# A change to a kernel

A Trainium2 kernel in Tile. Each change is traced through the code before it is run; then its result is given, and at the end why.

## The inputs

From the reference program:

~~~python
D_MODEL = 1024
BATCH = 1
SEQ = 512
DEPTH = 2
GRID_W = 64
CTX_LEN = 256
HEAD_DIM = 64
ATTN_W = D_MODEL // 2
N_Q_HEADS = ATTN_W // HEAD_DIM
N_KV_HEADS = max(1, N_Q_HEADS // 4)
GQA_GROUP = N_Q_HEADS // N_KV_HEADS
KV_W = N_KV_HEADS * HEAD_DIM
ROPE_AXIS_DIM = HEAD_DIM // 2
ROPE_THETA = 10000.0
Q_BLOCK = 128
FOURIER_W = D_MODEL // 4
FOURIER_GROUPS = 4
FOURIER_GROUP_DIM = FOURIER_W // FOURIER_GROUPS
HYENA_W = D_MODEL - ATTN_W - FOURIER_W
HYENA_BANDS = 16
HYENA_EMB = 1 + 2 * HYENA_BANDS
HYENA_FILTER_W = 64
HYENA_FAST_DECAY = 0.3
HYENA_SLOW_DECAY = 1.5
HYENA_TARGET = 1e-2
MIX_W = ATTN_W + FOURIER_W + HYENA_W
Q0 = 0
K0 = ATTN_W
V0 = K0 + KV_W
F0 = V0 + KV_W
H0 = F0 + FOURIER_W
IN_W = H0 + 3 * HYENA_W
D_FF = int(math.ceil(8 * D_MODEL / 3 / 128)) * 128
NORM_EPS = 1e-6
kernel_name = 'hybrid_attn_fourier_hyena_dit'
~~~

The reference program's inputs, by name, type and shape:

~~~text
x: float32 [1, 512, 1024]
c: float32 [1, 1024]
ctx: float32 [1, 256, 1024]
c_ctx: float32 [1024]
w_mod: float32 [2, 1024, 6144]
b_mod: float32 [2, 6144]
g_pre_mix: float32 [2, 1024]
g_post_mix: float32 [2, 1024]
g_pre_ffn: float32 [2, 1024]
g_post_ffn: float32 [2, 1024]
w_in: float32 [2, 1024, 1792]
g_q: float32 [2, 64]
g_k: float32 [2, 64]
w_fourier: float32 [2, 256, 256]
w_hy_conv: float32 [2, 3, 768]
b_hy_conv: float32 [2, 768]
hy_w1: float32 [2, 33, 64]
hy_b1: float32 [2, 64]
hy_fr1: float32 [2, 64]
hy_w2: float32 [2, 64, 64]
hy_b2: float32 [2, 64]
hy_fr2: float32 [2, 64]
hy_w3: float32 [2, 64, 512]
hy_bias: float32 [2, 256]
w_out: float32 [2, 1024, 1024]
w_up: float32 [2, 1024, 5632]
w_ffn_conv: float32 [2, 3, 5632]
b_ffn_conv: float32 [2, 5632]
w_down: float32 [2, 2816, 1024]
~~~

## The kernel

This version passes the check below. Parts that the changes do not touch are left out, as marked.

~~~python
import math
import concourse.bass as bass
import concourse.tile as tile
from concourse import mybir
from concourse.masks import make_identity
F32 = mybir.dt.float32
F32R = mybir.dt.float32r
I32 = mybir.dt.int32
AF = mybir.ActivationFunctionType
ALU = mybir.AluOpType
AX = mybir.AxisListType
PSUM = bass.MemoryType.PSUM
DRAM = bass.MemoryType.DRAM
P = 128
D = 1024
KD = 8
L = 512
C = 256
HD = 64
NH = 8
NKV = 2
DFF = 2816
MF = DFF // P
# ... lines 24 to 33 left out
    def __init__(self, name, T, idx):
        self.name, self.T, self.NT, self.idx = name, T, T // P, idx
# ... lines 36 to 42 stand in the diff
        self.sb, self.psw, self.psn, self.dr = pools
        self.n = 0
        self.now = 0.0
        self.fillers = []
        self.X = Stream("x", L, 0)
        self.Cx = Stream("c", C, 1)
    def phase(self, s):
        pass
    def add(self, name, gen, lane="mod"):
        self.fillers.append([gen, self.now, name, lane])
    def step(self, f):
        self.phase(f[2])
        try:
            c, w = next(f[0])
        except StopIteration:
            self.fillers.remove(f)
            return
        self.now += c
        f[1] = self.now + w
    def ready(self, skip=None):
        lanes = {skip}
        for f in self.fillers:
            if f[3] not in lanes and f[1] <= self.now:
                return f
            lanes.add(f[3])
    def pump(self, g, skip=None):
        end = self.now + g
# ... lines 70 to 76 stand in the diff
        while any(f[2] == name for f in self.fillers):
# ... lines 78 to 90 stand in the diff
    def tl(self, shape, dt, tag, s=None):
        return self.sb.tile(shape, dt, tag=tag, name=self.nm(s or tag), bufs=BUFS.get(tag, 1))
    def M(self, s, dt=F32R):
        return self.tl([P, 1024], dt, "M", s)
    def T(self, cols, s="t", dt=F32, parts=P):
        return self.tl([P, 512], dt, "T", s)[:parts, :cols]
    def small(self, s, cols, bufs=4, tag=None):
        return self.sb.tile([P, cols], F32, tag=tag or s, bufs=bufs, name=self.nm(s))
    def pw(self):
        return self.psw.tile([P, 1024], F32, tag="w", name=self.nm("pw"))
    def pn(self):
        return self.psn.tile([P, 512], F32, tag="n", name=self.nm("pn"))
    def split(self, hi, lo, src, el=None):
        nc = self.nc
        nc.scalar.copy(hi, src)
        (el or nc.vector).tensor_tensor(lo, src, f32(hi), op=ALU.subtract)
    def load_w(self, src, shape=None):
# ... lines 108 to 110 left out
        h, lo = self.tl(shape, F32R, "Wh"), self.tl(shape, F32R, "Wl")
        self.split(h, lo, r)
        return h, lo
    def mm3(self, ps, l, r, first, last):
        nc = self.nc
        nc.tensor.matmul(ps, l[0], r[0], start=first, stop=False)
        nc.tensor.matmul(ps, l[0], r[1], start=False, stop=False)
        nc.tensor.matmul(ps, l[1], r[0], start=False, stop=last)
# ... lines 119 to 127 left out
        for _ in range(3):
# ... lines 129 to 143 left out
    def consts(self):
        nc, I = self.nc, self.I
# ... lines 146 to 154 left out
        for l in range(2):
            v = t(f"vec{l}", [P, V_N])
            nc.sync.dma_start(v, I["vec"][l])
            self.vec.append(v)
        self.sel = t("sel", [P, 2, P])
        nc.sync.dma_start(self.sel, I["sel"])
        self.bd = t("bd", [P, 2, P])
# ... lines 162 to 172 stand in the diff
                g = j % 4
                nc.tensor.matmul(ps[32 * g : 32 * g + 32, :], self.cpad[:, j, :], w[:, k, :], start=j < 4, stop=j >= 4, skip_group_check=True)
            if q < 3:
                yield 0.44, 1.2
        s = self.T(512, "mods")
# ... lines 178 to 184 stand in the diff
        B = self.small("modB", 16, 2).rearrange("p (k s) -> p k s", s=2)
        for dst, off in ((B, 0), (A, 1)):
# ... lines 187 to 193 stand in the diff
                view = pt.rearrange("p (c g r) -> p c r g", c=4, g=4)[:, :, 0:2, :]
                nc.vector.tensor_reduce(dst[:, 4 * h : 4 * h + 4, :], view, axis=AX.X, op=ALU.add)
                yield 0.44, 0.0
            bias = vec[:, V_BMOD + which * 24 + off * 8 : V_BMOD + which * 24 + off * 8 + 8]
            nc.vector.tensor_tensor(dst, dst, bias.unsqueeze(2).broadcast_to([P, 8, 2]), op=ALU.add)
        g = vec[:, (V_GPF if which else V_GPM) :][:, 0:8].unsqueeze(2).broadcast_to([P, 8, 2])
        nc.vector.scalar_tensor_tensor(A, A, 1.0, g, op0=ALU.add, op1=ALU.mult)
        out[l, which] = (A, B)
    def mod_gate(self, l, which, streams):
        nc, I = self.nc, self.I
        G = [self.M("G", F32) for _ in streams]
        for h in range(2):
            o = []
            yield from self.mod_block(l, which * 6 + 4 + h, o)
            bb = [self.T(512, "bb") for _ in range(2)]
            for e in range(2):
                nc.gpsimd.dma_start(bb[e], I["rows"][l, which * 2 + e, h].partition_broadcast(P))
            for st, g in zip(streams, G):
                ps = self.pn()
                nc.tensor.matmul(ps, self.sel[:, st.idx, :], o[0], start=True, stop=True)
                gh = g[:, h * 512 : (h + 1) * 512]
                nc.vector.tensor_tensor(gh, ps, bb[0], op=ALU.add)
                nc.gpsimd.tensor_tensor(gh, gh, bb[1], op=ALU.mult)
                yield CF512, 0.0
        for st, g in zip(streams, G):
            st.G[which] = g
    def norm_rows(self, st, xt, ss=None):
        st.xn = []
        for t in range(st.NT):
            r = self.rstd_of(ss[t]) if ss else self.row_rstd(xt[t])
            n = self.M("xn", F32)
            self.nc.scalar.activation(n, xt[t], AF.Copy, scale=r)
            st.xn.append(n)
    def norm_cols(self, st, AB):
        nc = self.nc
        T, NT = st.T, st.NT
        A, B = AB
        st.h = []
        kp = 512 // T
        tl = None
        for k in range(KD):
# ... lines 235 to 243 left out
            if k % kp == 0:
                tl = self.M("h").rearrange("p (k e t) -> p k e t", k=kp, e=2)
            hi, lo = tl[:, k % kp, 0, :], tl[:, k % kp, 1, :]
# ... lines 247 to 249 left out
    def proj_acc(self, st, name, l, h, tok_ap, ncol=512):
        acc = [self.pw() for _ in range((st.NT + 1) // 2)]
        for q in range(4):
            hi, lo = self.load_w(self.I[name][l, h, q], [P, 2, 512])
# ... lines 254 to 263 left out
    def par(self, st, a, t):
        half = st.NT // 2
        par, i = t // half, t % half
        return a[:, i * 256 + par : i * 256 + 256 : 2]
    def load_gains(self, l):
        nc, I = self.nc, self.I
        gq = self.tl([P, 4, HD], F32, "gq")
        nc.sync.dma_start(gq, I["gqk"][l].partition_broadcast(P))
        nc.vector.tensor_scalar(gq[:, 0:2], gq[:, 0:2], HD**-0.5, None, op0=ALU.mult)
# ... lines 273 to 285 stand in the diff
        v = lambda s: self.T(nh * HD, s).rearrange("p (h d) -> p h d", d=HD)
        n = v("qn")
        nc.vector.tensor_tensor(n, raw, rstd.unsqueeze(2).broadcast_to([P, nh, HD]), op=ALU.mult)
        if not rope:
            nc.vector.tensor_tensor(n, n, self.gq[:, 2 * e, :].unsqueeze(1).broadcast_to([P, nh, HD]), op=ALU.mult)
            return n
        tab = self.tabs[e]
# ... lines 293 to 302 left out
    def head_sumsq(self, dst, ps, n):
# ... lines 304 to 306 left out
        nc.vector.tensor_reduce(dst, sq.rearrange("p (h d) -> p h d", d=HD), axis=AX.X, op=ALU.add)
    def proj_q(self, l, st):
        nc = self.nc
        yield from self.proj_acc(st, "w_in_t", l, 0, self.nat)
        qraw = [self.M("qraw", F32).rearrange("p (t h d) -> p t h d", t=2, d=HD) for _ in range(st.NT // 2)]
        qss = self.small("qss", st.NT * NH, 1, tag=f"qss{st.name}")
# ... lines 313 to 318 stand in the diff
        yield 0.0, 6.0
        pend = []
        for t in range(st.NT):
            o = self.head_norm_rope(qraw[t // 2][:, t % 2], NH, rstd[:, t * NH : (t + 1) * NH], 0, t, st is self.X)
            qs = self.M("qs").rearrange("p (h e d) -> p h e d", h=NH, e=2)
            for b in range(2):
                hs = slice(4 * b, 4 * b + 4)
                self.split(qs[:, hs, b, :], qs[:, hs, 1 - b, :], o[:, hs])
            yield 0.0, 2.0
            for b in range(2):
                ps = self.pn()
                for h in range(4):
                    nc.tensor.transpose(ps[:, h * P : (h + 1) * P], f32(qs[:, b * 4 + h].rearrange("p e d -> p (e d)")), self.ident)
                m = min(hp, 4)
                for i in range(0, 4, hp):
                    h0 = b * 4 + i
                    nc.scalar.copy(st.Q[h0 // hp][:, h0 % hp : h0 % hp + m, t * P : (t + 1) * P], ps.rearrange("p (h t) -> p h t", t=P)[:, i : i + m, :])
                yield 4 * CTR, 0.0
# ... lines 337 to 340 left out
    def proj_kvf(self, l, st, full):
        nc = self.nc
        yield from self.proj_acc(st, "w_in_t", l, 1, self.par, 512 if full else 256)
        kt0 = 0 if st is self.Cx else 2
        kss = self.small("kss", st.NT * NKV, 1, tag="kss" + st.name)
        kraw = self.T(st.T, "kraw").rearrange("p (t h d) -> p t h d", h=NKV, d=HD)
        if full:
            st.f = [self.M("f").rearrange("p (t e d) -> p t e d", t=2, e=2) for _ in range(st.NT // 2)]
        for t in range(st.NT):
            ps = self.acc[t]
            nc.scalar.copy(kraw[:, t], ps[:, 0:P].rearrange("p (h d) -> p h d", d=HD))
            self.head_sumsq(kss[:, t * NKV : (t + 1) * NKV], ps[:, 0:P], P)
            for h in range(NKV):
                v = self.V_[h][:, kt0 + t]
                self.split(v[:, 0:HD], v[:, HD:P], ps[:, P + h * HD : P + (h + 1) * HD])
# ... lines 356 to 361 stand in the diff
            o = self.head_norm_rope(kraw[:, t], NKV, rstd[:, t * NKV : (t + 1) * NKV], 1, t, st is self.X)
            ks = self.sb.tile([P, NKV, 2, HD], F32R, tag="ks", bufs=2, name=self.nm("ks"))
            self.split(ks[:, :, 0, :], ks[:, :, 1, :], o)
            yield 0.0, 1.5
            ps = self.pn()
# ... lines 367 to 377 left out
        T = dst.shape[1]
        nc.scalar.activation(dst, ps, AF.Identity, scale=w1, bias=b)
        nc.vector.scalar_tensor_tensor(dst[:, 1:T], ps[:, 0 : T - 1], w0, dst[:, 1:T], op0=ALU.mult, op1=ALU.add)
        nc.vector.scalar_tensor_tensor(dst[:, 0 : T - 1], ps[:, 1:T], w2, dst[:, 0 : T - 1], op0=ALU.mult, op1=ALU.add)
    def proj_hyena(self, l, st):
        nc = self.nc
        vec = self.vec[l]
        n = 2 if st is self.X else 4
        tl = [self.M("uc", F32).rearrange("p (m t) -> p m t", m=n) for _ in range(4 // n)]
        ap = [t[:, m, :] for t in tl for m in range(n)]
        st.x0, st.u = ap[0:2], ap[2:4]
        for m in (2, 4, 3, 5, 0, 1):
            w = self.load_w(self.I["w_in_c"][l, m], [P, KD, P])
            ps = self.pn()[:, : st.T]
            for k in range(KD):
                self.mm3(ps, (w[0][:, k, :], w[1][:, k, :]), st.h[k], k == 0, k == KD - 1)
                if k % 2 and k < KD - 1:
                    yield 6 * C512 * st.T / 512, 0.0
            cw = [vec[:, V_HCW + 6 * j + m : V_HCW + 6 * j + m + 1] for j in range(3)]
            dst = self.T(st.T, "v") if m >= 4 else (st.x0 + st.u)[m]
            self.conv3(dst, ps, *cw, vec[:, V_HCB + m : V_HCB + m + 1])
            if m >= 4:
                nc.gpsimd.tensor_tensor(st.u[m - 4], st.u[m - 4], dst, op=ALU.mult)
            yield 6 * C512 * st.T / 512, 0.0
    def sine(self, ps, b, fr, T):
# ... lines 403 to 405 left out
        nc.vector.tensor_scalar(a, ps, b, fr, op0=ALU.add, op1=ALU.mult)
        nc.vector.tensor_scalar(n, a, 1.0 / TWO_PI, ROUND, op0=ALU.mult, op1=ALU.add)
        nc.vector.tensor_scalar(n, n, -ROUND, None, op0=ALU.add)
        for c in (CW1, CW2, CW3):
            nc.vector.scalar_tensor_tensor(a, n, -c, a, op0=ALU.mult, op1=ALU.add)
# ... lines 411 to 431 stand in the diff
        for j in range(2):
            ps = self.pn()
            nc.tensor.matmul(ps[0:64, : st.T], w, src, start=True, stop=True)
            src = self.sine(ps[0:64, : st.T], hw[:, j : j + 1], hw[:, 2 + j : 3 + j], st.T)
            w = w2
            yield CF512 * st.T / 512, 6.0
        sd = []
        acc = self.T(512, "facc")
        for t in range(st.NT):
            par, i = t // half, t % half
# ... lines 442 to 451 left out
            f = self.half2("fsd")
            nc.gpsimd.tensor_tensor(f[:, 0, :], dec[:, 0:256], dec[:, 256:512], op=ALU.add)
            nc.gpsimd.tensor_tensor(f[:, 1, :], dec[:, 0:256], dec[:, 256:512], op=ALU.subtract)
            q = self.M("sd").rearrange("p (e s d) -> p e s d", e=2, s=2)
# ... lines 456 to 462 stand in the diff
        inv = self.T(256, "finv")
        nc.vector.reciprocal(inv, ps[:, 0:256])
        nc.vector.tensor_scalar(inv, inv, 1.0 / st.T, None, op0=ALU.mult)
        ivb = inv.unsqueeze(1).broadcast_to([P, 2, 256])
        yield CF512, 3.0
        nf = st.NT // 2
        K = []
# ... lines 470 to 476 stand in the diff
            nc.gpsimd.tensor_tensor(Kt[:, :, 0, :], ee, eo, op=ALU.add)
            nc.gpsimd.tensor_tensor(Kt[:, 0, 1, :], ee[:, 0], eo[:, 0], op=ALU.subtract)
            nc.gpsimd.tensor_tensor(Kt[:, 1, 1, :], eo[:, 1], ee[:, 1], op=ALU.subtract)
            if ft == 0:
                pm = self.pn()
                for r in range(half):
                    for e in range(2):
                        nc.tensor.matmul(pm[0:32, 0:256], mats[2][0][:, r, 0:32], sd[r][:, e, 0, :], start=r == 0 and e == 0, stop=r == half - 1 and e == 1)
                mid = self.half2("kmid")[0:1]
                nc.vector.tensor_tensor(mid[:, 0, :], pm[0:1, 0:256], inv[0:1], op=ALU.mult)
                nc.vector.tensor_copy(mid[:, 1, :], eo[0:1, 1, :])
                nc.gpsimd.tensor_scalar(Kt[0:1, 0], Kt[0:1, 0], 0.5, None, op0=ALU.mult)
                nc.gpsimd.tensor_scalar(Kt[0:1, 1], Kt[0:1, 1], 0.0, None, op0=ALU.mult)
                nc.sync.dma_start(keep["mid"], mid)
# ... lines 491 to 503 stand in the diff
        nc = self.nc
        vec = self.vec[l]
# ... lines 506 to 512 stand in the diff
            ps = self.pn()
            for m in range(2):
                nc.tensor.transpose(ps[:, m * P : (m + 1) * P], u[m][:, s0 : s0 + 255 : 2], self.ident)
            if t % 2 == 0:
                q2 = self.M("ut").rearrange("p (t e d) -> p t e d", t=2, e=2)
# ... lines 518 to 540 stand in the diff
            if ft == 0:
# ... lines 542 to 555 stand in the diff
            nc.vector.tensor_tensor(Yt[:, 1], Yt[:, 1], T1[:, 0], op=ALU.add)
            F = U
            nc.vector.tensor_tensor(F[:, 0, 0], Yt[:, 0, 0], Yt[:, 0, 1], op=ALU.add)
            nc.gpsimd.tensor_tensor(F[:, 0, 1], Yt[:, 0, 0], Yt[:, 0, 1], op=ALU.subtract)
            nc.vector.tensor_tensor(F[:, 1, 0], Yt[:, 1, 0], Yt[:, 1, 1], op=ALU.subtract)
            nc.gpsimd.tensor_tensor(F[:, 1, 1], Yt[:, 1, 0], Yt[:, 1, 1], op=ALU.add)
            if ft == 0:
                kc, ks = mid[:, 0, :], mid[:, 1, :]
                a, b = self.half2("uma")[0:1], self.half2("umb")[0:1]
                nc.gpsimd.tensor_tensor(a, cs, kc.unsqueeze(1).broadcast_to([1, 2, 256]), op=ALU.mult)
# ... lines 566 to 591 stand in the diff
        nc.gpsimd.dma_start(w, self.I["w_fourier"][l])
        self.cw = [self.M("cw").rearrange("p (e s d) -> p e s d", e=2, s=2) for _ in range(2)]
        for k in range(2):
            ps = self.pn()
            for s in range(2):
                nc.tensor.matmul(ps[:, s * 256 : (s + 1) * 256], self.bd[:, s, :], w[:, k, :], start=True, stop=True)
            self.split(self.cw[k][:, 0], self.cw[k][:, 1], ps.rearrange("p (s d) -> p s d", s=2))
# ... lines 599 to 614 stand in the diff
        for m in range(2):
            for par in range(2):
                ps = self.pn()
# ... lines 618 to 624 stand in the diff
                yield half * 3 * C512 * st.T / 512, 0.0
        cw = self.cw
        for o in range(2):
            ps = [self.pn(), self.pn()]
            for par in range(2):
                j = 0
                for m in range(2):
                    for s in range(2):
                        self.mm3(ps[par][:, :H], (cw[m][:, 0, s, o * P : (o + 1) * P], cw[m][:, 1, s, o * P : (o + 1) * P]),
                                 (At[m, par][:, 0, s * H : (s + 1) * H], At[m, par][:, 1, s * H : (s + 1) * H]), j == 0, j == 3)
                        j += 1
            od = self.T(H, "od")
            nc.scalar.copy(od, ps[1][:, :H])
            mx = self.mixf(st, 4 + o)
            nc.vector.tensor_tensor(mx[:, :H], ps[0][:, :H], od, op=ALU.add)
            nc.vector.tensor_tensor(mx[:, H:], ps[0][:, :H], od, op=ALU.subtract)
            yield 24 * C256, 0.0
    def scores(self, st, h, t):
# ... lines 643 to 648 left out
        ps = self.pw()
# ... lines 650 to 654 left out
        nm = self.small("nmax", 1, 4)
# ... lines 656 to 658 left out
        st.p[h, t] = p
# ... lines 660 to 671 left out
    def attention(self, st):
        nc = self.nc
        NKT = 6 if st is self.X else 2
        T, NT = st.T, st.NT
        st.p, st.den = {}, {}
# ... lines 677 to 686 left out
        for h in range(NH):
# ... lines 688 to 690 left out
            owed = NT
# ... lines 692 to 720 left out
    def mixf(self, st, k):
        n = 1024 // st.T
        if k // n not in st.mix:
            st.mix[k // n] = self.M("mix", F32).rearrange("p (k t) -> p k t", k=n)
        return st.mix[k // n][:, k % n, :]
    def residual(self, st, t, src, which, ss=None):
        nc = self.nc
# ... lines 728 to 738 stand in the diff
        kp = 512 // T
        st.h = []
        for k in range(KD):
            if k % kp == 0:
                tl = self.M("mx").rearrange("p (k e t) -> p k e t", k=kp, e=2)
            v = tl[:, k % kp]
            self.split(v[:, 0], v[:, 1], self.mixf(st, k))
            st.h.append((v[:, 0], v[:, 1]))
        st.y = [self.M("y", F32) for _ in range(NT)]
# ... lines 748 to 753 left out
        for q in range(4):
            hi, lo = self.load_w(self.I["w_out"][l, 1, q], [P, 2, 512])
# ... lines 756 to 765 left out
    def ffn(self, l, streams):
        nc = self.nc
        vec = self.vec[l]
        G = 2
        for st in streams:
            st.y = [self.M("y", F32) for _ in range(st.NT)]
        both = len(streams) > 1
        X = self.X
        g, gc = {}, {}
        def up(m):
# ... lines 776 to 810 left out
        def down(ms, first):
            w = {k: self.load_w(self.I["w_down"][l, k]) for k in ms}
            for st in streams[::-1]:
                gg = g if st is X else gc
                for t in range(st.NT):
                    ts = slice(t * P, (t + 1) * P)
                    for h in range(2):
                        hs = slice(h * 512, (h + 1) * 512)
                        ps = self.pn()
                        for j, k in enumerate(ms):
                            self.mm3(ps, (gg[k][:, 0, ts], gg[k][:, 1, ts]), (w[k][0][:, hs], w[k][1][:, hs]), j == 0, j == len(ms) - 1)
                        y = st.y[t][:, hs]
                        if first:
                            nc.scalar.copy(y, ps)
# ... lines 825 to 844 stand in the diff
            x = self.M("x", F32)
            self.nc.sync.dma_start(x, src[t])
            r.append(x)
        return r
    def run(self):
        nc, I = self.nc, self.I
        X, Cx = self.X, self.Cx
        self.consts()
        src = {"x": I["x"], "c": I["ctx"]}
# ... lines 854 to 863 stand in the diff
            self.load_gains(l)
            self.alloc_kv()
            Cx.mix, X.mix = {}, {}
            self.go(f"norm_c{l}", self.norm_cols(Cx, AB[l, 0]))
# ... lines 868 to 928 stand in the diff
    with (
        tc.tile_pool(name="sb", bufs=1) as sb,
        tc.tile_pool(name="psw", bufs=2, space=PSUM) as psw,
        tc.tile_pool(name="psn", bufs=4, space=PSUM) as psn,
        tc.tile_pool(name="dr", bufs=1, space=DRAM) as drp,
    ):
        d = lambda n, shape: drp.tile(shape, F32, name=n)
        dr = {n: d("spill_" + n, [T // P, P, D]) for n, T in (("c", C), ("x0", L), ("x1", L), ("x2", L))}
# ... lines 937 to 939 left out
def _hilo(a):
    import numpy as np
    a = np.asarray(a, np.float64)
    f = a.astype(np.float32)
    hi = ((f.view(np.uint32) + np.uint32(0x800)) & np.uint32(0xFFFFF000)).view(np.float32)
    lo = (a - hi.astype(np.float64)).astype(np.float32)
    lo = ((lo.view(np.uint32) + np.uint32(0x800)) & np.uint32(0xFFFFF000)).view(np.float32)
    return hi, lo
def _shape_constants():
    import numpy as np
    c = {}
    for name, T in (("x", L), ("c", C)):
        H = T // 2
        R = H // P
        ev, od, k = 2 * np.arange(H), 2 * np.arange(H) + 1, np.arange(H)
        fwd = []
        for fn in (np.cos, np.sin):
            for n in (ev, od):
                fwd.append(fn(2 * np.pi * ((n[:, None] * k[None, :]) % (2 * T)) / (2 * T)))
        alt = np.where(np.arange(H) % 2 == 0, 1.0, -1.0)
        fwd[2][:, 0] = alt
        fwd[3][:, 0] = alt
# ... lines 962 to 975 stand in the diff
        bands = np.linspace(1e-4, 15, 16, dtype=f)
        ang = f(2.0 * math.pi) * np.arange(T, dtype=f)[:, None] / f(T) * bands[None, :]
        z = np.concatenate([t, np.cos(ang), -np.sin(ang)], -1).astype(f)
        c[f"z_{name}"] = z
        deltas = np.abs(np.linspace(math.log(1e-2) / 1.5, math.log(1e-2) / 0.3, 256, dtype=f))
        dec = np.exp(-t * deltas[None, :]).astype(f)
# ... lines 982 to 989 left out
    col = np.tile(np.arange(64, dtype=f), L // 64)
    inv = f(10000.0) ** (-np.arange(0, 32, 2, dtype=f) / f(32))
    ar, ac = row[:, None] * inv[None, :], col[:, None] * inv[None, :]
    cos = np.concatenate([np.cos(ar), np.cos(ar), np.cos(ac), np.cos(ac)], 1)
    sin = np.concatenate([-np.sin(ar), np.sin(ar), -np.sin(ac), np.sin(ac)], 1)
    perm = np.concatenate([np.arange(0, L, 2), np.arange(1, L, 2)])
# ... lines 996 to 1002 stand in the diff
            sel[32 * g + s, s, :] = 1.0
# ... lines 1004 to 1006 left out
    bd = np.zeros((P, 2, P))
# ... lines 1008 to 1013 left out
def _layout(i):
# ... lines 1015 to 1028 left out
    a["gqk"] = np.stack([i["g_q"], i["g_q"][:, sw], i["g_k"], i["g_k"][:, sw]], 1).reshape(2, 1, 4, HD)
    half = lambda w: w.reshape(2, 4, 2, P, 2, 512).transpose(0, 4, 1, 3, 2, 5)
    a["w_in_t"] = half(i["w_in"][:, :, :1024])
    a["w_in_c"] = i["w_in"][:, :, 1024:].reshape(2, KD, P, 6, P).transpose(0, 3, 2, 1, 4)
    a["w_out"] = half(i["w_out"])
# ... lines 1034 to 1044 stand in the diff
    import concourse.bacc as _bacc
    from concourse.bass_utils import run_bass_kernel_spmd as _run
    nc = _bacc.Bacc("TRN2", target_bir_lowering=False, num_devices=1)
    arrays = {**_layout(inputs), **_shape_constants()}
    I = {n: nc.dram_tensor(n, v.shape, mybir.dt.from_np(v.dtype), kind="ExternalInput").ap() for n, v in arrays.items()}
    out = nc.dram_tensor("out_0", (L // P, P, D), F32, kind="ExternalOutput").ap()
# ... lines 1051 to 1054 left out
~~~

## The check

Each version is built for the chip and then run in the instruction-level simulator with its race detector on. The run must end, and the outputs must be finite and agree with the reference within bounds. A version can fail by a data race, a semaphore race, a deadlock, NaN or inf, wrong values, a read of memory that it has not written, or a refusal by the build. The simulator fills memory that was never written with NaN and refuses most reads of bytes that still belong to an earlier tile. Tile gives a tile its slot at its first write; tiles of one tag take their slots in the order in which the code first writes them, while other ready work may be reordered; a deadlock over slots is found when the kernel is built. The race detector takes semaphore waits and drains, with what follows from them, as order. Queue order serves between TensorE's matmuls and transposes, except in the row-tile case below; on another engine it does not order a compute instruction's write after an earlier compute instruction's read, whatever the distance. It also counts as data races, when nothing orders them, two engines on one PSUM bank and 32-partition quadrant, reads included; two matmuls from different row tiles of one tiling mode into one bank and quadrant; and two Pool instructions in which different Q7 cores both read or both write the same 16 partitions, the cores being counted from each operand's start partition. A wait on an engine's compute instruction covers its earlier compute instructions. Most reads of SBUF or PSUM bytes last written under another tensor's name are refused, padding included.

## Change 1, to the kernel above

~~~diff
--- before.py
+++ after.py
@@ -36,7 +36,7 @@
 def f32(ap):
     return ap.bitcast(F32)
 C512, C256, CTR, CF512 = 0.216, 0.109, 0.109, 0.86
-BUFS = {"M": 25, "T": 6, "L": 4, "Wr": 3, "Wh": 4, "Wl": 4, "Wm": 2, "XR": 2}
+BUFS = {"M": 27, "T": 6, "L": 8, "Wr": 3, "Wh": 4, "Wl": 4, "Wm": 2}
 class Net:
     def __init__(self, tc, I, out, pools):
         self.tc, self.nc, self.I, self.out = tc, tc.nc, I, out
@@ -70,7 +70,15 @@
         while self.now < end:
             f = self.ready(skip)
             if f is None:
-                return
+                heads = {}
+                for f in self.fillers:
+                    heads.setdefault(f[3], f[1])
+                nxt = [v for k, v in heads.items() if k != skip]
+                if not nxt or min(nxt) >= end:
+                    self.now = end
+                    return
+                self.now = min(nxt)
+                continue
             self.step(f)
     def need(self, name):
         lane = [f[3] for f in self.fillers if f[2] == name]
@@ -78,13 +86,25 @@
             f = next(f for f in self.fillers if f[3] == lane[0])
             self.pump(f[1] - self.now, lane[0])
             self.step(f)
-    def go(self, name, gen):
+    def go(self, name, gen, bg=0.0):
         self.phase(name)
+        owed = 0.0
         for c, w in gen:
             self.now += c
             if w > 0:
                 self.pump(w)
                 self.phase(name)
+            owed += c * bg
+            while owed > 0:
+                f = self.ready()
+                if f is None:
+                    break
+                t = self.now
+                self.step(f)
+                owed -= max(self.now - t, 0.05)
+                self.now = t
+                self.phase(name)
+            owed = min(owed, 1.0)
     def nm(self, s):
         self.n += 1
         return f"{s}{self.n}"
@@ -162,11 +182,11 @@
         nc.sync.dma_start(self.bd, I["bd"])
         self.ones = t("ones", [P, P])
         nc.vector.memset(self.ones, 1.0)
-    def mod_block(self, l, b, out):
+    def mod_block(self, l, b, out, tag="Wm"):
         nc, I = self.nc, self.I
         ps = self.pn()
         for q in range(4):
-            w = self.tl([P, 2, 512], F32, "Wm")
+            w = self.tl([P, 2, 512], F32, tag, "wm")
             nc.sync.dma_start(w, I["w_mod"][l, b, q])
             for k in range(2):
                 j = 2 * q + k
@@ -178,7 +198,7 @@
         nc.scalar.copy(s, ps)
         out.append(s)
         yield 0.44, 1.0
-    def mod_chan(self, l, which, out):
+    def mod_chan(self, l, which, out, tag="Wm"):
         nc = self.nc
         vec = self.vec[l]
         A = self.small("modA", 16, 2).rearrange("p (k s) -> p k s", s=2)
@@ -187,7 +207,7 @@
             blk = which * 6 + off * 2
             for h in range(2):
                 o = []
-                yield from self.mod_block(l, blk + h, o)
+                yield from self.mod_block(l, blk + h, o, tag)
                 pt = self.pn()
                 for c in range(4):
                     nc.tensor.transpose(pt[:, c * P : (c + 1) * P], o[0][:, c * P : (c + 1) * P], self.ident)
@@ -273,13 +293,13 @@
         self.gq = gq
     def rope_tables(self):
         nc, I = self.nc, self.I
-        rc = self.tl([P, 2, 2, 4, HD], F32, "L", "rc")
-        nc.gpsimd.dma_start(rc, I["rope"])
         self.tabs = []
         for e in range(2):
+            rc = self.tl([P, 2, 4, HD], F32, "L", "rc")
+            nc.gpsimd.dma_start(rc, I["rope"][e])
             tab = self.sb.tile([P, 2, 4, HD], F32, tag="rtab", bufs=2, name=self.nm("rtab"))
             for s in range(2):
-                nc.gpsimd.tensor_tensor(tab[:, s], rc[:, e, s], self.gq[:, 2 * e + s, :].unsqueeze(1).broadcast_to([P, 4, HD]), op=ALU.mult)
+                nc.gpsimd.tensor_tensor(tab[:, s], rc[:, s], self.gq[:, 2 * e + s, :].unsqueeze(1).broadcast_to([P, 4, HD]), op=ALU.mult)
             self.tabs.append(tab)
     def head_norm_rope(self, raw, nh, rstd, e, t, rope):
         nc = self.nc
@@ -313,6 +333,9 @@
         for t in range(st.NT):
             nc.scalar.copy(qraw[t // 2][:, t % 2], self.acc[t].rearrange("p (h d) -> p h d", d=HD))
             self.head_sumsq(qss[:, t * NH : (t + 1) * NH], self.acc[t], 512)
+        self.add("q" + st.name, self.post_q(st, qraw, qss), "qk")
+    def post_q(self, st, qraw, qss):
+        nc = self.nc
         rstd = self.rsqrt(qss, 1.0 / HD, EPS)
         hp = 1024 // st.T
         st.Q = [self.M("Q").rearrange("p (h t) -> p h t", t=st.T) for _ in range(NH // hp)]
@@ -356,6 +379,9 @@
             if full:
                 fv = st.f[t // 2][:, t % 2]
                 self.split(fv[:, 0, :], fv[:, 1, :], ps[:, 256:512])
+        self.add("k" + st.name, self.post_k(st, kraw, kss, kt0), "qk")
+    def post_k(self, st, kraw, kss, kt0):
+        nc = self.nc
         rstd = self.rsqrt(kss, 1.0 / HD, EPS)
         yield 0.0, 5.0
         for t in range(st.NT):
@@ -411,21 +437,26 @@
         nc.vector.tensor_scalar(a, a, PI_LO, -PI_LO, op0=ALU.min, op1=ALU.max)
         nc.scalar.activation(a, a, AF.Sin)
         return a
-    def dft(self, key, st, which):
-        if st is self.X:
-            t = self.tl([P, 2, 2, 256], F32R, "L", "dft")
-        else:
-            t = self.sb.tile([P, 2, 1, P], F32R, tag="dftc", bufs=4, name=self.nm("dftc"))
-        self.nc.gpsimd.dma_start(t, self.I[f"{key}_{st.name}"][which])
-        return t[:, 0], t[:, 1]
+    def dft(self, key, st, ft, n):
+        r = []
+        for which in range(n):
+            if key == "hdft":
+                t = self.tl([P, 2, st.NT // 2, P], F32R, "L", "dft")
+            else:
+                t = self.tl([P, 2, st.T // 2], F32R, "L", "dft")
+            self.nc.gpsimd.dma_start(t, self.I[f"{key}_{st.name}"][which, ft])
+            r.append((t[:, 0], t[:, 1]))
+        return r
     def half2(self, s):
         return self.T(512, s).rearrange("p (s d) -> p s d", s=2)
     def filter(self, l, st, keep):
         nc, I = self.nc, self.I
         half = st.NT // 2
-        hw = self.tl([64, 644], F32, "hw")
+        hw = self.tl([64, 132], F32, "hw")
         nc.gpsimd.dma_start(hw, I["hyw"][l])
-        w1, w2, w3 = hw[0:33, 4:68], hw[:, 68:132], hw[:, 132:644]
+        w3 = self.tl([64, 512], F32, "L", "hw3")
+        nc.gpsimd.dma_start(w3, I["hyw3"][l])
+        w1, w2 = hw[0:33, 4:68], hw[:, 68:132]
         zT = self.T(st.T, "zT", parts=33)
         nc.gpsimd.dma_start(zT, I["zT_" + st.name])
         src, w = zT, w1
@@ -456,7 +487,6 @@
             self.split(q[:, 0], q[:, 1], f)
             sd.append(q)
             yield CF512, 2.0
-        mats = [self.dft("hdft", st, j) for j in range(4)]
         ps = self.pn()
         for e in range(2):
             nc.tensor.matmul(ps[:, 0:256], self.ones, acc[:, e * 256 : (e + 1) * 256], start=e == 0, stop=e == 1)
@@ -470,7 +500,8 @@
         for ft in range(nf):
             Kt = self.M("K", F32).rearrange("p (s q d) -> p s q d", s=2, q=2)
             pe, po = self.pn(), self.pn()
-            yield from self.dft_fwd(st, pe, po, mats, ft, lambda t, s: (sd[t][:, 0, s, :], sd[t][:, 1, s, :]))
+            mats = self.dft("hdft", st, ft, 4)
+            yield from self.dft_fwd(st, pe, po, mats, lambda t, s: (sd[t][:, 0, s, :], sd[t][:, 1, s, :]))
             ee, eo = self.half2("kee"), self.half2("keo")
             nc.vector.tensor_tensor(ee, pe.rearrange("p (s d) -> p s d", s=2), ivb, op=ALU.mult)
             nc.vector.tensor_tensor(eo, po.rearrange("p (s d) -> p s d", s=2), ivb, op=ALU.mult)
@@ -491,13 +522,12 @@
             nc.sync.dma_start(keep["K"][ft], Kt)
             K.append(Kt)
             yield half * 2 * C256, 2.0
-    def dft_fwd(self, st, pe, po, mats, ft, src):
+    def dft_fwd(self, st, pe, po, mats, src):
         half = st.NT // 2
-        fs = slice(ft * P, (ft + 1) * P)
         for s in range(2):
             for ps, mat, par in ((pe, mats[2 * s], 0), (po, mats[2 * s + 1], 1)):
                 for r in range(half):
-                    self.mm3(ps[:, s * 256 : (s + 1) * 256], (mat[0][:, r, fs], mat[1][:, r, fs]), src(par * half + r, s), r == 0, r == half - 1)
+                    self.mm3(ps[:, s * 256 : (s + 1) * 256], (mat[0][:, r, :], mat[1][:, r, :]), src(par * half + r, s), r == 0, r == half - 1)
             if s == 0:
                 yield half * 6 * C256, 0.0
     def hyena(self, l, st, keep):
@@ -506,7 +536,7 @@
         H, half = st.T // 2, st.NT // 2
         nf = H // P
         u = st.u
-        mats = [self.dft("hdft", st, j) for j in range(4)]
+        v4 = lambda t: t.rearrange("p (s q d) -> p s q d", s=2, q=2)
         ut = []
         for t in range(st.NT):
             s0 = (t % half) * 256 + t // half
@@ -518,23 +548,22 @@
             q = q2[:, t % 2]
             self.split(q[:, 0, :], q[:, 1, :], ps[:, 0:256])
             ut.append(q)
-            yield 2 * CTR, 0.0
-        K = []
+            yield 2 * CTR, 0.5
+        yps = None
         for ft in range(nf):
-            Kt = self.M("K", F32).rearrange("p (s q d) -> p s q d", s=2, q=2)
+            mats = self.dft("hdft", st, ft, 4)
+            Kt = v4(self.M("K", F32))
             nc.sync.dma_start(Kt, keep["K"][ft])
-            K.append(Kt)
-        mid = self.half2("kmid")[0:1]
-        nc.sync.dma_start(mid, keep["mid"])
-        yield 0.0, 2.0
-        Us = []
-        for ft in range(nf):
+            if ft == 0:
+                mid = self.half2("kmid")[0:1]
+                nc.sync.dma_start(mid, keep["mid"])
             pe, po = self.pn(), self.pn()
-            yield from self.dft_fwd(st, pe, po, mats, ft, lambda t, s: (ut[t][:, 0, :], ut[t][:, 1, :]))
+            yield from self.dft_fwd(st, pe, po, mats, lambda t, s: (ut[t][:, 0, :], ut[t][:, 1, :]))
+            inv = self.dft("hinv", st, ft, 4)
             eo = self.half2("ueo")
             nc.scalar.copy(eo, po.rearrange("p (s d) -> p s d", s=2))
             ee = pe.rearrange("p (s d) -> p s d", s=2)
-            U = self.M("U", F32).rearrange("p (s q d) -> p s q d", s=2, q=2)
+            U = v4(self.M("U", F32))
             nc.vector.tensor_tensor(U[:, :, 0, :], ee, eo, op=ALU.add)
             nc.vector.tensor_tensor(U[:, 0, 1, :], ee[:, 0], eo[:, 0], op=ALU.subtract)
             nc.vector.scalar_tensor_tensor(U[:, 1, 1, :], ee[:, 1], -1.0, eo[:, 1], op0=ALU.mult, op1=ALU.add)
@@ -542,14 +571,7 @@
                 cs = self.half2("ucs")[0:1]
                 nc.scalar.copy(cs[:, 0, :], pe[0:1, 256:512])
                 nc.scalar.copy(cs[:, 1, :], po[0:1, 256:512])
-            Us.append(U)
-            yield half * 6 * C256, 0.0
-        inv = [[self.dft("hdft", st, 0), self.dft("hinv", st, 1)], [self.dft("hinv", st, 0), self.dft("hinv", st, 2)]]
-        Y = []
-        for ft in range(nf):
-            U, Kt = Us[ft], K[ft]
-            Yt = self.M("Y", F32).rearrange("p (s q d) -> p s q d", s=2, q=2)
-            T1 = self.M("Y1", F32).rearrange("p (s q d) -> p s q d", s=2, q=2)
+            Yt, T1 = v4(self.M("Y", F32)), v4(self.M("Y1", F32))
             nc.vector.tensor_tensor(Yt, U, Kt[:, 0].unsqueeze(1).broadcast_to([P, 2, 2, 256]), op=ALU.mult)
             nc.gpsimd.tensor_tensor(T1, U, Kt[:, 1].unsqueeze(1).broadcast_to([P, 2, 2, 256]), op=ALU.mult)
             nc.vector.tensor_tensor(Yt[:, 0], Yt[:, 0], T1[:, 1], op=ALU.subtract)
@@ -566,26 +588,27 @@
                 nc.gpsimd.tensor_tensor(b, cs, ks.unsqueeze(1).broadcast_to([1, 2, 256]), op=ALU.mult)
                 nc.gpsimd.tensor_tensor(F[0:1, 1, 0], a[:, 0], b[:, 1], op=ALU.subtract)
                 nc.gpsimd.tensor_tensor(F[0:1, 1, 1], a[:, 1], b[:, 0], op=ALU.add)
-            yh, yl = (self.M(s).rearrange("p (s q d) -> p s q d", s=2, q=2) for s in ("Yh", "Yl"))
+            yh, yl = v4(self.M("Yh")), v4(self.M("Yl"))
             self.split(yh, yl, F)
-            Y.append((yh, yl))
-        yield 0.0, 10.0
+            yield half * 6 * C256, 12.0
+            if ft == 0:
+                yps = [self.pn() for _ in range(2)]
+            for m in range(2):
+                ms = slice(m * P, (m + 1) * P)
+                for par in range(2):
+                    o = yps[m][:, par * H : (par + 1) * H]
+                    for s_ in range(2):
+                        mat = inv[2 * par + s_]
+                        self.mm3(o, (yh[:, s_, par, ms], yl[:, s_, par, ms]), mat, ft == 0 and s_ == 0 and par == 0, ft == nf - 1 and s_ == 1 and par == 1)
+            if ft < nf - 1:
+                yield 24 * max(C256, C256 * H / 256), 0.0
         for m in range(2):
-            ms = slice(m * P, (m + 1) * P)
-            ps = self.pn()
-            for par in range(2):
-                o = ps[:, par * H : (par + 1) * H]
-                for ft in range(nf):
-                    yh, yl = Y[ft]
-                    for s_ in range(2):
-                        mat = inv[par][s_]
-                        self.mm3(o, (yh[:, s_, par, ms], yl[:, s_, par, ms]), (mat[0][:, ft, :], mat[1][:, ft, :]), ft == 0 and s_ == 0, ft == nf - 1 and s_ == 1)
             tf = self.T(512, "tf")[:, : st.T]
             nc.vector.scalar_tensor_tensor(
                 tf.rearrange("p (a e) -> p e a", e=2), u[m].rearrange("p (a e) -> p e a", e=2), vec[:, V_HB + m : V_HB + m + 1],
-                ps[:, : st.T].rearrange("p (e a) -> p e a", e=2), op0=ALU.mult, op1=ALU.add)
+                yps[m][:, : st.T].rearrange("p (e a) -> p e a", e=2), op0=ALU.mult, op1=ALU.add)
             nc.gpsimd.tensor_tensor(self.mixf(st, 6 + m), tf, st.x0[m], op=ALU.mult)
-            yield nf * 12 * max(C256, C256 * H / 256), 0.0
+        yield 24 * max(C256, C256 * H / 256), 0.0
     def fourier_w(self, l):
         nc = self.nc
         w = self.half2("fw")
@@ -599,16 +622,15 @@
     def fourier(self, l, st):
         nc = self.nc
         H, half = st.T // 2, st.NT // 2
-        mats = []
+        mats = {}
         for par in range(2):
-            if st is self.X:
-                hi, lo = (self.tl([P, 2, 512], F32R, "L", "fd") for _ in range(2))
-            else:
-                t = self.T(512, "fdc", F32R).rearrange("p (e r n) -> p e r n", e=2, r=1)
-                hi, lo = t[:, 0], t[:, 1]
-            nc.gpsimd.dma_start(hi, self.I[f"fdft_{st.name}"][par, 0])
-            nc.gpsimd.dma_start(lo, self.I[f"fdft_{st.name}"][par, 1])
-            mats.append((hi, lo))
+            for r in range(half):
+                mt = []
+                for e in range(2):
+                    t = self.tl([P, st.T], F32R, "L", "fd")
+                    nc.gpsimd.dma_start(t, self.I[f"fdft_{st.name}"][par, e, r])
+                    mt.append(t)
+                mats[par, r] = mt
         self.fourier_w(l)
         yield 1.8, 0.0
         At = {}
@@ -618,7 +640,7 @@
                 for r in range(half):
                     t = par * half + r
                     fv = st.f[t // 2][:, t % 2]
-                    self.mm3(ps[:, : st.T], (fv[:, 0, m * P : (m + 1) * P], fv[:, 1, m * P : (m + 1) * P]), (mats[par][0][:, r, :], mats[par][1][:, r, :]), r == 0, r == half - 1)
+                    self.mm3(ps[:, : st.T], (fv[:, 0, m * P : (m + 1) * P], fv[:, 1, m * P : (m + 1) * P]), mats[par, r], r == 0, r == half - 1)
                 a = (self.M("At") if st is self.X else self.T(512, "At", F32R)).rearrange("p (e t) -> p e t", e=2)
                 self.split(a[:, 0], a[:, 1], ps[:, : st.T])
                 At[m, par] = a
@@ -728,11 +750,9 @@
         y = st.y[t]
         r = self.rstd_of(ss) if ss is not None else self.row_rstd(y)
         nc.vector.scalar_tensor_tensor(y, y, r, st.G[which], op0=ALU.mult, op1=ALU.mult)
-        for h in range(2):
-            hs = slice(h * 512, (h + 1) * 512)
-            x = self.tl([P, 512], F32, "XR")
-            nc.sync.dma_start(x, src[:, hs])
-            nc.vector.tensor_tensor(y[:, hs], x, y[:, hs], op=ALU.add)
+        x = self.tl([P, D], F32, "Wm", "xr")
+        nc.sync.dma_start(x, src)
+        (nc.gpsimd if t % 2 else nc.vector).tensor_tensor(y, x, y, op=ALU.add)
     def mix_out(self, l, st, src, dst):
         nc = self.nc
         T, NT = st.T, st.NT
@@ -825,20 +845,18 @@
                         else:
                             nc.vector.tensor_tensor(y, y, ps, op=ALU.add)
                         yield 3 * len(ms) * C512, 0.0
-                    self.done_tile(st, t, ms)
-        groups = [list(range(a, a + G)) for a in range(0, MF, G)]
+                    if ms[-1] == MF - 1:
+                        self.tail(st, t)
+        groups = [list(range(a, a + G)) for a in range(0, MF - 4, G)] + [list(range(MF - 4, MF))]
+        self.add("gate_f", self.mod_gate(l, 1, streams))
         for i, ms in enumerate(groups):
-            yield from up(ms[0])
-            if i:
-                yield from down(groups[i - 1], i == 1)
-            yield from up(ms[1])
-        self.add("gate_f", self.mod_gate(l, 1, streams))
+            for j, m in enumerate(ms):
+                yield from up(m)
+                if i and j == 0:
+                    yield from down(groups[i - 1], i == 1)
         yield 0.0, 6.0
         self.need("gate_f")
         yield from down(groups[-1], False)
-    def done_tile(self, st, t, ms):
-        if ms[-1] == MF - 1 and self.tail:
-            self.tail(st, t)
     def load_x(self, src, st):
         r = []
         for t in range(st.NT):
@@ -854,10 +872,10 @@
         AB = {}
         keep = self.dr["keep"]
         X.G, Cx.G = {}, {}
-        self.add("filter_c", self.filter(0, Cx, keep["c"]), "filter")
-        self.add("filter_x", self.filter(0, X, keep["x0"]), "filter")
+        self.add("filter_c", self.filter(0, Cx, keep["c"]), "spec")
+        self.add("filter_x0", self.filter(0, X, keep["x0"]), "spec")
         self.norm_rows(Cx, self.load_x(src["c"], Cx))
-        self.go("mod00", self.mod_chan(0, 0, AB))
+        self.go("mod00", self.mod_chan(0, 0, AB, "M"), 1.0)
         for l in range(2):
             last = l == 1
             act = [X] if last else [X, Cx]
@@ -868,61 +886,68 @@
             if last:
                 self.go("kvf_c1", self.proj_kvf(l, Cx, False))
             else:
-                self.go("hyp_c", self.proj_hyena(l, Cx))
-                self.go("kvf_c", self.proj_kvf(l, Cx, True))
-                self.go("q_c", self.proj_q(l, Cx))
+                self.go("hyp_c", self.proj_hyena(l, Cx), 0.3)
+                self.add("hyena_c", self.hyena(l, Cx, keep["c"]), "spec")
                 self.add("gate00", self.mod_gate(0, 0, act))
-                self.go("four_c", self.fourier(l, Cx))
+                self.go("kvf_c", self.proj_kvf(l, Cx, True), 0.3)
+                self.go("q_c", self.proj_q(l, Cx), 0.3)
                 self.need("filter_c")
-                self.go("hyena_c", self.hyena(l, Cx, keep["c"]))
-                self.go("attn_c", self.attention(Cx))
+                self.add("four_c", self.fourier(l, Cx), "spec")
+                self.need("kc")
+                self.need("qc")
+                self.norm_rows(X, self.load_x(src["x"], X))
+                self.go("attn_c", self.attention(Cx), 0.5)
+                self.need("four_c")
                 self.need("gate00")
-                self.need("filter_x")
-                self.norm_rows(X, self.load_x(src["x"], X))
                 self.add("norm_x", self.norm_cols(X, AB[l, 0]), "norm")
-                self.go("out_c", self.mix_out(l, Cx, src["c"], self.dr["c"]))
+                self.go("out_c", self.mix_out(l, Cx, src["c"], self.dr["c"]), 0.5)
                 src["c"] = self.dr["c"]
                 self.need("norm_x")
             if last:
                 self.go("norm_x", self.norm_cols(X, AB[l, 0]))
             self.rope_tables()
-            self.go("hyp_x", self.proj_hyena(l, X))
-            self.go("kvf_x", self.proj_kvf(l, X, True))
             if last:
+                self.need("kc")
                 self.add("gate10", self.mod_gate(1, 0, act))
-            self.go("q_x", self.proj_q(l, X))
             self.add("mod_f", self.mod_chan(l, 1, AB))
-            self.go("four_x", self.fourier(l, X))
-            self.go("hyena_x", self.hyena(l, X, keep[f"x{l}"]))
-            self.go("attn_x", self.attention(X))
+            self.go("hyp_x", self.proj_hyena(l, X), 0.2)
+            self.need(f"filter_x{l}")
+            self.add("hyena_x", self.hyena(l, X, keep[f"x{l}"]), "spec")
+            self.go("kvf_x", self.proj_kvf(l, X, True), 0.4)
+            self.go("q_x", self.proj_q(l, X), 0.4)
+            self.need("hyena_x")
+            self.go("four_x", self.fourier(l, X), 0.3)
+            self.need("kx")
+            self.need("qx")
+            self.go("attn_x", self.attention(X), 0.2)
             if last:
                 self.need("gate10")
             self.need("mod_f")
             if not last:
                 self.norm_rows(Cx, self.load_x(src["c"], Cx))
                 self.add("norm_cf", self.norm_cols(Cx, AB[l, 1]), "norm")
-            self.go("out_x", self.mix_out(l, X, src["x"], self.dr[f"x{l}"]))
+            self.go("out_x", self.mix_out(l, X, src["x"], self.dr[f"x{l}"]), 0.1)
             src["x"] = self.dr[f"x{l}"]
             self.norm_rows(X, X.y)
             if not last:
-                self.add("filter_x1", self.filter(1, X, keep["x1"]), "filter")
+                self.add("filter_x1", self.filter(1, X, keep["x1"]), "spec")
+                self.add("mod10", self.mod_chan(1, 0, AB))
                 self.need("norm_cf")
             self.go("norm_xf", self.norm_cols(X, AB[l, 1]))
-            if not last:
-                self.add("mod10", self.mod_chan(1, 0, AB))
             def tail(st, t):
                 self.residual(st, t, src[st.name][t], 1)
                 if last:
                     nc.sync.dma_start(self.out[t], st.y[t])
                 elif st is X:
                     nc.sync.dma_start(self.dr["x2"][t], st.y[t])
+                elif t == 1:
+                    self.norm_rows(Cx, Cx.y)
             self.tail = tail
-            self.go("ffn", self.ffn(l, act))
+            self.go("ffn", self.ffn(l, act), 0.1)
             if not last:
                 self.need("mod10")
                 self.need("filter_x1")
                 src["x"] = self.dr["x2"]
-                self.norm_rows(Cx, Cx.y)
                 self.norm_rows(X, X.y)
 def hybrid(tc, I, out):
     eng = mybir.EngineType
@@ -962,14 +987,14 @@
         def tiles(m):
             h, l = _hilo(m)
             return np.stack([a.reshape(R, P, -1).transpose(1, 0, 2) for a in (h, l)], 1)
-        c[f"hdft_{name}"] = np.stack([tiles(m) for m in fwd])
-        c[f"hinv_{name}"] = np.stack([tiles(fwd[j].T) for j in (1, 2, 3)])
+        c[f"hdft_{name}"] = np.stack([tiles(m).reshape(P, 2, R, R, P).transpose(3, 0, 1, 2, 4) for m in fwd])
+        c[f"hinv_{name}"] = np.stack([tiles(fwd[j].T).transpose(2, 0, 1, 3) for j in (0, 2, 1, 3)])
         sc = 1.0 / math.sqrt(T * 64)
         fd = []
         for n in (ev, od):
             ang = 2 * np.pi * ((n[:, None] * k[None, :]) % T) / T
             m = np.concatenate([np.cos(ang), np.sin(ang)], 1) * sc
-            fd.append(np.stack([a.reshape(R, P, T).transpose(1, 0, 2) for a in _hilo(m)]))
+            fd.append(np.stack([a.reshape(R, P, T) for a in _hilo(m)]))
         c[f"fdft_{name}"] = np.stack(fd)
         f = np.float32
         t = np.linspace(0.0, 1.0, T, dtype=f)[:, None]
@@ -996,7 +1021,7 @@
     tabs = []
     for order in (np.arange(L), perm):
         tabs.append(np.stack([a[order].reshape(4, P, 64).transpose(1, 0, 2) for a in (cos, sin)], 1))
-    c["rope"] = np.stack(tabs, 1).astype(f)
+    c["rope"] = np.stack(tabs).astype(f)
     sel = np.zeros((P, 2, P), f)
     for g in range(4):
         for s in range(2):
@@ -1034,11 +1059,11 @@
     a["w_up"] = i["w_up"].reshape(2, KD, P, 2, MF, P).transpose(0, 4, 3, 2, 1, 5)
     a["w_down"] = i["w_down"].reshape(2, MF, P, D)
     a["w_fourier"] = i["w_fourier"].reshape(2, 2, P, 256).transpose(0, 2, 1, 3)
-    hyw = np.zeros((2, 64, 644), np.float32)
+    hyw = np.zeros((2, 64, 132), np.float32)
     hyw[:, :, 0], hyw[:, :, 1], hyw[:, :, 2], hyw[:, :, 3] = i["hy_b1"], i["hy_b2"], i["hy_fr1"], i["hy_fr2"]
     hyw[:, :33, 4:68] = i["hy_w1"]
     hyw[:, :, 68:132] = i["hy_w2"]
-    hyw[:, :, 132:] = i["hy_w3"]
+    a["hyw3"] = i["hy_w3"]
     a["hyw"] = hyw
     return {k: np.ascontiguousarray(v) for k, v in a.items()}
 def kernel(**inputs):
~~~

### Trace

1. The diff, hunk by hunk.
- `BUFS`: M 25→27, L 4→8, XR gone.
- `pump`/`go`: the model clock now jumps to the next head; `bg` runs fillers.
- `mod_block`/`mod_chan`: tag parameter, Wm or M.
- `rope_tables`: one L tile per e.
- `proj_q`/`proj_kvf`: tails become fillers `post_q`/`post_k` in lane "qk".
- `dft`: per-ft L tiles. `filter`: `hw` shrinks to 132 columns, `w3` moves to an L tile.
- `dft_fwd`: no `fs` slice. `hyena`: one ft loop, `yps` banks held across it.
- `fourier`: up to eight `fd` L tiles. `residual`: whole-row `xr` in Wm, add on Pool or Vector.
- `ffn`: last group of four, `gate_f` added first, tail called directly.
- `run`: new filler order. Host arrays `hdft`, `hinv`, `fdft`, `rope`, `hyw`, `hyw3` change layout.

2. Space. M grows 2×4096 = 8192 bytes. L was 4×4096 = 16384; each L tile is now at most 2048 bytes ([P,2,2,128], [P,2,256], [P,512], [P,2,4,64], all 4 bytes wide), so 8×2048 = 16384. XR gives back 2×2048 = 4096, `hw` 512×4 = 2048, `dftc` 4×1024 = 4096. The net change is −2048 bytes, so space is no obstacle.

3. Scheduler loops. Can `pump` spin? `ready` returns None only when each lane head outside `skip` has a time above `now`, so `self.now = min(nxt)` strictly advances, or the branch `min(nxt) >= end` returns. In `go`, each filler step lowers `owed` by at least 0.05. `add` within a generator only appends, outside any iteration of the list. Both loops end.

4. `hdft`. `tiles(m)` is (P,2,R,H). Reshape to (P,2,R,R,P) and transpose(3,0,1,2,4) gives (ft,P,2,R,P). `[which, ft]` gives [P,2,R,P], matching `[P, 2, st.NT // 2, P]`: R=2 for x, 1 for c. `mat[0][:, r, :]` equals the former `[:, r, fs]`. In `filter`, `mats[2][0][:, r, 0:32]` stands under `ft == 0`, the same first 32 frequencies.

5. `hinv`. Is the order right? `fwd` is cos-even, cos-odd, sin-even, sin-odd. The array order (0,2,1,3) with index `2 * par + s_` gives par 0: cos-even, sin-even; par 1: cos-odd, sin-odd. Formerly par 0 took `hdft` 0 untransposed; cos(2π·2n·k/2T) is symmetric in n and k, so `fwd[0].T` holds the same numbers. The shape (R,P,2,H) indexed by ft fits `[P, 2, st.T // 2]`. The values agree.

6. Other arrays. `fdft[par, e, r]` is [P,T], and `mats[par, r]` is [hi, lo], which `mm3` takes as r[0], r[1]. `rope[e]` is (P,2,4,64). `hyw3[l]` must be [64,512], the width its former slot 132:644 had. Each new tile is filled by its own DMA before its first read, under its own name.

7. `yps` accumulation. Two regions, columns 0:H and H:2H, share a bank. For x, ft=0, m=0: par 0, s_=0 issues start=True, clearing the written-bits of the bank. Par 0, s_=1 adds. Par 1, s_=0 has start=False: bits at H:2H are clear, so it overwrites; its next two matmuls add. At ft=1 all have start=False and add. The stop comes only on par 1, s_=1, ft=nf−1, the last for the bank. The Trainium skill's PSUM page names this idiom for two groups on disjoint columns: `first_mm` on the first matmul only. A second start at par 1 with the ft loop outside would clear par 0's bits and lose its ft=0 part at ft=1, but `par == 0` in the start expression excludes that. For c, nf=1, H=128, the same sequence ends at ft=0. All outputs span 128 partitions with K=128, so no two row tiles meet.

8. Could a group check object? Bank-wide there is one start and one stop, not interleaved starts. `mod_block` sets `skip_group_check=True` and has four starts in one bank; no such pattern arises here. Only the check's unseen details remain.

9. PSUM slots. At ft=1 hyena_x holds yps[0], yps[1], pe and po: all four of `psn`, across the yield in `dft_fwd`. If `post_k` asks for `pn` there, is it a cycle? Its transpose waits; the tiles that hyena's s=1 matmuls read, `mats` and `ut`, are both already placed, so they can likely still run. Then `ueo` and U read pe/po and free them with no new PSUM tile first. A cycle would need T or M to be held by the blocked side: `ks` has 2 slots and `qn` goes free at its split, so one blocked step does not fill T's six. A long-held `mod_block` bank is the other candidate: `mod_f` costs about 8.8 and sits ahead of hyena_x in the list, while hyena's ft=0 carries a wait of 12.0 before yps exists. The overlap is unlikely.

10. L slots. Hyena takes 4 mats plus 4 inv = 8 per ft; the next mats reuse slots after the forward matmuls, which need nothing later. `fourier` for x holds exactly 8 to m=1, in the main line after `need("hyena_x")`. The c forms run in lane "spec", serially. `rope_tables` at l=0 follows `need("four_c")`; at l=1 `filter_x1` is already drained. No competing L holder is open.

11. T slots. `four_c` holds 4 At tiles, `post_k` kraw, `mod_gate` mods plus two bb: 8 against 6. But `four_c` stands behind filter_x0 and hyena_c, while `gate00` and `kc` began earlier. `need("kc")` and `need("qc")` drain before attention. A cycle is possible in principle, and nothing printed forces it.

12. FFN. Groups are 0..17 in twos, then 18..21: 22 in all. The last `down` loads four Wh and four Wl tiles, exactly their slots. M while the last group builds: h 12, y 6, G 2 = 20, plus g/gc, whose allocation is left out; one M tile per m and stream would reach 27 at m=21 before one stream's h tiles go free for the next. That is tight but not over, on the printed counts.

13. Engines and order. `(nc.gpsimd if t % 2 else nc.vector).tensor_tensor(y, x, y)` has SBUF operands only, legal on Pool. `tail` for c at t=1 norms Cx.y after both residuals, since `streams[::-1]` takes c first and t=0 precedes t=1. The later x work does not write Cx.y. G[1] is set because `need("gate_f")` precedes the last down.

14. Names and data readiness. "kc", "qc", "kx", "qx" match `"k" + st.name` and its q twin. Mix for c: `need("four_c")` drains hyena_c too, being ahead in the lane. For x, `need("hyena_x")` precedes `attn_x` and `out_x`. K from `keep` is written by filters that were needed first or precede in "spec".

15. Weighing. No certain fault appears. Layouts, accumulation flags and space close. What remains is a slot cycle in M, T or psn under the new filler interleaving, which the left-out lines keep from being totalled; it would show at build as a deadlock. The riskiest new access is par 1's unstarted accumulation in yps, closed by `ft == 0 and s_ == 0 and par == 0`. The forecast is that the version passes.

Verdict before the run: it passes the check (chance of passing: 75 in 100).

### Result

The version deadlocked.

~~~text
DeadlockException: Deadlock detected!
Tile wm2146_11104 (needed by I-11105, InstDMACopy from kernel.py::190) is waiting for a slot of tag 'Wm' of pool 'sb' (bufs=2); all of that tag's slots are held by wm2114_10963, wm2128_11031.
Tile pn2110_10926 (needed by I-10933, InstMatmult from kernel.py::136) is waiting for a slot of tag 'n' of pool 'psn' (bufs=4); all of that tag's slots are held by pn2096_10838, pn2098_10849, pn2099_10850, pn2109_10925.
Tile Wh2511_12594 (needed by I-12596, InstTensorCopy from kernel.py::125) is waiting for a slot of tag 'Wh' of pool 'sb' (bufs=4); all of that tag's slots are held by Wh2112_10941, Wh2126_11015, Wh2505_12534, Wh2508_12564.
Tile Wr2523_12670 (needed by I-12671, InstDMACopy from kernel.py::130) is waiting for a slot of tag 'Wr' of pool 'sb' (bufs=3); all of that tag's slots are held by Wr2510_12592, Wr2513_12622, Wr2520_12664.
If the tiles on a line above must be live at the same time, raise bufs= for their tag or give some of them another tag.
  line 1076, in kernel: with tile.TileContext(nc) as tc:
~~~

## Trying a fix

The stuck `psn` line is `pn2110_10926`, first written by I-10933. Six matmuls fit between its creation and that write: the `pe` half of `dft_fwd` for x. So `pn2109` and `pn2110` are `pe` and `po`, and the consecutive `pn2098`, `pn2099` are `yps`, held since ft=0. `pn2096` is likely the bank of `mod_block`, whose later weights `wm2114`, `wm2128` and `wm2146` were created after I-10933. Five banks are wanted from four, and the mod matmuls that would free one stand behind I-10933; the Wh, Wr and Wm lines follow. Step 9 named this overlap but called it unlikely. The change's `yps` across the ft loop set it off. A repair must end each inverse bank's life within its own ft; patching `mod_block` alone would leave four banks held across a yield.

~~~diff
--- before.py
+++ after.py
@@ -550,5 +550,4 @@
             ut.append(q)
             yield 2 * CTR, 0.5
-        yps = None
         for ft in range(nf):
             mats = self.dft("hdft", st, ft, 4)
@@ -592,21 +591,22 @@
             self.split(yh, yl, F)
             yield half * 6 * C256, 12.0
-            if ft == 0:
-                yps = [self.pn() for _ in range(2)]
             for m in range(2):
                 ms = slice(m * P, (m + 1) * P)
+                ps = self.pn()
                 for par in range(2):
-                    o = yps[m][:, par * H : (par + 1) * H]
+                    o = ps[:, par * H : (par + 1) * H]
                     for s_ in range(2):
                         mat = inv[2 * par + s_]
-                        self.mm3(o, (yh[:, s_, par, ms], yl[:, s_, par, ms]), mat, ft == 0 and s_ == 0 and par == 0, ft == nf - 1 and s_ == 1 and par == 1)
+                        self.mm3(o, (yh[:, s_, par, ms], yl[:, s_, par, ms]), mat, s_ == 0, s_ == 1)
+                uv = u[m].rearrange("p (a e) -> p e a", e=2)
+                pv = ps[:, : st.T].rearrange("p (e a) -> p e a", e=2)
+                if ft == 0:
+                    nc.vector.scalar_tensor_tensor(uv, uv, vec[:, V_HB + m : V_HB + m + 1], pv, op0=ALU.mult, op1=ALU.add)
+                else:
+                    nc.vector.tensor_tensor(uv, uv, pv, op=ALU.add)
             if ft < nf - 1:
                 yield 24 * max(C256, C256 * H / 256), 0.0
         for m in range(2):
-            tf = self.T(512, "tf")[:, : st.T]
-            nc.vector.scalar_tensor_tensor(
-                tf.rearrange("p (a e) -> p e a", e=2), u[m].rearrange("p (a e) -> p e a", e=2), vec[:, V_HB + m : V_HB + m + 1],
-                yps[m][:, : st.T].rearrange("p (e a) -> p e a", e=2), op0=ALU.mult, op1=ALU.add)
-            nc.gpsimd.tensor_tensor(self.mixf(st, 6 + m), tf, st.x0[m], op=ALU.mult)
+            nc.gpsimd.tensor_tensor(self.mixf(st, 6 + m), u[m], st.x0[m], op=ALU.mult)
         yield 24 * max(C256, C256 * H / 256), 0.0
     def fourier_w(self, l):
~~~

Each inverse bank is now written and read in one step, so hyena holds two banks across a yield, `mod_block` one, leaving one for `post_k`. The ft=0 sum goes into `u`, whose transposes precede it, so no M, L or T slot is added and the `tf` tile goes. The groups in one bank follow each other, so the second start loses nothing. The risk left is another slot cycle in M or T that this one hid, in attention or the ffn. Chance of passing: 66 in 100.

The patched version passed the check.

The run confirms that closing each inverse bank within its own ft removes the deadlock; the patched version was not run on a chip. It did not test the guess that `pn2096` is a `mod_block` bank, and it does not show that a repair "must" take this form: one that keeps other generators from holding a bank beside hyena's four was not tried. The patch cures the fault for the check. It gives up the accumulation of both ft in PSUM: the ft=0 sum now goes through `u` on Vector. The background runs and per-ft tables of the change stay.

## Why change 1 failed

The deciding rule is the message's: a tile needs a slot while all four of its tag are held, and no holder can be released first. Before the change `hyena` ran in the main line and finished the forward transforms of both ft before it opened one `ps` per m, so it held at most two banks and a suspended filler's bank still fitted.

On a chip. The build stops while the instructions are being ordered, so no program exists and nothing reaches a chip.

The trace in hindsight. Step 9 went wrong. It counted "all four of `psn`" and named the `mod_block` bank, then closed with "The overlap is unlikely." For `post_k` it treated `pe` and `po` as already placed, and asked about a later `pn` request. With one bank open elsewhere, `po` itself cannot be placed.

The timing argument added only costs: four blocks at 4×0.44 + 0.44 = 2.2 make 8.8. It left out the waits in `yield 0.44, 1.2` (three times) and `yield 0.44, 1.0`, which are 4.6 per block and 18.4 in all. During these `ready` can pass to the "spec" lane and step `hyena_x`. At l = 1 `gate10` stands in the same lane first, adding more blocks. The printed `add` calls and yields show that a suspended `mod_block` can stand beside hyena's ft 1.

"A cycle would need T or M" was also false; PSUM slots and matmul order suffice. Step 15 still listed a psn cycle as open, but it called par 1's accumulation the riskiest access, and nothing in the message concerns that.

Step 11 left a possible T cycle open. The patched version keeps those `fourier` and `post_k` lines, and it passed.

To carry over. When a generator becomes a filler and keeps PSUM tiles across yields, add its peak to every bank that another suspended generator can hold, and compare the sum with `bufs`. Where its own peak already equals `bufs`, one open accumulator whose remaining matmuls are traced later can be enough for a deadlock.
